# A change to a kernel

A Trainium2 kernel in raw Bass. Each change is traced through the code before it is run; then its result is given, and at the end why.

## The inputs

From the reference program:

~~~python
D_MODEL = 1024
BATCH = 1
SEQ = 512
DEPTH = 1
GRID_W = 64
CTX_LEN = 256
FNET_DIM = 512
FNET_GROUPS = 4
FNET_GROUP_DIM = FNET_DIM // FNET_GROUPS
HG_DIM = 512
HG_HEADS = 4
HG_HEAD_DIM = HG_DIM // HG_HEADS
HG_CHUNK = 16
D_FF = 2816
CONV_K = 3
N_MOD = 6
EPS = 1e-6
OFF_FNET = 0
OFF_Q = OFF_FNET + FNET_DIM
OFF_FF = OFF_Q + HG_DIM
OFF_FB = OFF_FF + HG_DIM
OFF_I = OFF_FB + HG_DIM
OFF_G = OFF_I + HG_DIM
OFF_GA = OFF_G + HG_DIM
OFF_GB = OFF_GA + D_MODEL
IN_DIM = OFF_GB + D_MODEL
DEPTH_2 = 2
N_MIXERS = 2
RET_HEADS = 4
RET_QK_DIM = D_MODEL // RET_HEADS
RET_V_DIM = 2 * D_MODEL // RET_HEADS
RET_CHUNK = 128
DECAY_EXP_FWD = 5.0
DECAY_EXP_BWD = 5.5
ROPE_BASE = 10000.0
CONV_WIDTH = 3
FFN_HIDDEN = -(-8 * D_MODEL // (3 * 256)) * 256
N_RET_LAYERS = (DEPTH_2 + N_MIXERS - 1) // N_MIXERS
N_CONV_LAYERS = DEPTH_2 // N_MIXERS
_drawn_inputs = setup_inputs
def setup_inputs(seed=0):
    out = dict(first_inputs(seed))
    for name, value in second_inputs(seed + 1).items():
        if name != "x":
            out[name + "_2"] = value
    return out
def setup_inputs(seed=0):
    import zlib
    import numpy as np
    out = dict(_drawn_inputs(seed))
    spreads = {}
    factors = {'ctx': 8.0,
     'c_ctx': 8.0,
     'hg_lb': 8.0,
     'hg_onorm_g': 4.394,
     'ffn_conv_b': 8.0,
     'norm_mix_2': 3.888,
     'norm_ffn_2': 6.544,
     'final_norm_2': 2.698}
    for name, (base, spread) in spreads.items():
        noise = np.random.default_rng([zlib.crc32(name.encode()), seed]).standard_normal(out[name].shape)
        drawn = base * np.exp(spread * noise) if base else spread * noise
        out[name] = jnp.asarray(drawn.astype(out[name].dtype))
    for name, factor in factors.items():
        out[name] = (out[name] * factor).astype(out[name].dtype)
    return out
~~~

## The kernel

This version passes the check below. Parts that the changes do not touch are left out, as marked.

~~~python
from contextlib import ExitStack
import numpy as np
import concourse.bass as bass
from concourse import mybir
F32 = mybir.dt.float32
F32R = mybir.dt.float32r
I32 = mybir.dt.int32
ALU = mybir.AluOpType
ACT = mybir.ActivationFunctionType
P = 128
D = 1024
KT = D // P
L, LC = 512, 256
LT, LCT = L // P, LC // P
GRID = 64
ROWS = L // GRID
FF = 2816
HT = FF // P
HEADS = 4
# ... lines 20 to 22 left out
BLK = KT * P
RING = 4
RAW = 2
AHEAD = RING - 1
# ... lines 27 to 32 left out
B_OUT = B_MERGE + 24
B_UP = B_OUT + 8
B_DOWN = B_UP + 2 * HT
B_RET = B_DOWN + HT
# ... lines 37 to 41 left out
B_SD1 = B_SW1 + 2 * HT
N_BLOCKS = B_SD1 + HT
COLS = {}
_at = 0
for _name, _n in [("c", 8), ("c_ctx", 8), ("norm1", 8), ("norm2", 8), ("final1", 8), ("lb0", 4),
                  ("lb1", 4), ("onorm", 4), ("conv", HT * 20), ("ada_b", 144), ("mix", 16),
                  ("ffn", 16), ("final2", 8), ("sconv", 24)]:
    COLS[_name] = _at
    _at += _n
N_COLS = _at
KEYS = LT + LCT
DEC_W = L + (LT - 1) * P
# ... lines 54 to 60 stand in the diff
    def plus(self, n):
        return Block(self.at + n, self.i, self.per)
    def count(self, n=0):
        return self.at + n if self.i is None else self.i * self.per + (self.at + n)
    def loads(self):
        first = 16 * (self.at // RAW + 1)
        return first if self.i is None else self.i * (16 * self.per // RAW) + first
def program(nc, wstream, ada_kn, ada_nk, x_in, ctx1_in, ctx2_in, cols_in, crow_in, ident_in, masks_in,
            dft1_in, dft2_in, rope_in, dec_in, out):
    with ExitStack() as ctx:
        def sem(name):
            return ctx.enter_context(nc.semaphore(name))
# ... lines 73 to 82 left out
        w_raw = [sb(f"w_raw{s}", [P, BLK]) for s in range(RAW)]
        w_hi = [sb(f"w_hi{s}", [P, BLK], F32R) for s in range(RING)]
        w_lo = [sb(f"w_lo{s}", [P, BLK], F32R) for s in range(RING)]
# ... lines 86 to 98 left out
        ones = sb("ones", [P, P])
# ... lines 100 to 117 left out
        std = sb("std", [P, L], F32, r_scr + 4 * KB)
# ... lines 119 to 121 left out
        for n, at in ((1, r_arena + 72 * KB), (2, r_hx + 16 * KB)):
# ... lines 123 to 166 left out
        sgate = [sb(f"sgate{s}", [P, L], F32, r_hc + (88 + 2 * s) * KB) for s in range(2)]
        hidden = [sb(f"hidden{s}", [P, L], F32, r_hc + (92 + 2 * s) * KB) for s in range(2)]
# ... lines 169 to 185 left out
        rsq = [sb(f"rsq{s}", [P, L], F32, r_scr + 2 * KB * s) for s in range(2)]
# ... lines 187 to 196 left out
        bank = [ctx.enter_context(nc.psum_tensor(f"bank{n}", [P, L], F32)) for n in range(8)]
        bx, by = bank[0:2], bank[2:4]
        bn = bank[5]
        bw = bank[6:8]
        rbanks = [by[0], by[1], bx[0], bx[1], bw[0], bw[1]]
        acc = [[bw[0], bank[4]], [bw[1], bn]]
        raw_ready = [sem(f"raw_ready{s}") for s in range(RAW)]
        hi_ready, lo_ready, block_done = sem("hi_ready"), sem("lo_ready"), sem("block_done")
        x_free, y_free = sem("x_free"), sem("y_free")
        ada_in = [sem(f"ada_in{s}") for s in range(2)]
        ada_done = sem("ada_done")
        ada_cols = sem("ada_cols")
        x_landed, ctx_landed = sem("x_landed"), sem("ctx_landed")
        cols_landed, crow_landed, ident_landed = sem("cols_landed"), sem("crow_landed"), sem("ident_landed")
        dft1_landed, dft2_landed, masks_landed = sem("dft1_landed"), sem("dft2_landed"), sem("masks_landed")
        ada0_in = [sem(f"ada0_in{k}") for k in range(KT)]
        consts, crow_silu, scol_ready = sem("consts"), sem("crow_silu"), sem("scol_ready")
        turned, ada0_mm, ada0_rows, ada0_turned, ada0_ready = (
            sem("turned"), sem("ada0_mm"), sem("ada0_rows"), sem("ada0_turned"), sem("ada0_ready"))
        mod_ready = sem("mod_ready")
        lb_ready = sem("lb_ready")
        f_ready, k_ready, v_ready = sem("f_ready"), sem("k_ready"), sem("v_ready")
        kc_level, kc_turned, kd_ready, s0_mm, s_ready = (
            sem("kc_level"), sem("kc_turned"), sem("kd_ready"), sem("s0_mm"), sem("s_ready"))
        gs_ready = sem("gs_ready")
        level_ready, level_mm, chunk_ready = sem("level_ready"), sem("level_mm"), sem("chunk_ready")
        k_gathered = sem("k_gathered")
        k_turned, kd_copied, upd_mm, upd_done = sem("k_turned"), sem("kd_copied"), sem("upd_mm"), sem("upd_done")
        o_mm, o_ready, osq_ready, osum_mm, ostd, orstd, on_ready, yb_f, yb_h, yb_l = (
            sem("o_mm"), sem("o_ready"), sem("osq_ready"), sem("osum_mm"), sem("ostd"), sem("orstd"),
            sem("on_ready"), sem("yb_f"), sem("yb_h"), sem("yb_l"))
        pq_mm, pq_ready, ya_mm, ya_f, ya_h, ya_l = (
            sem("pq_mm"), sem("pq_ready"), sem("ya_mm"), sem("ya_f"), sem("ya_h"), sem("ya_l"))
        m_f, m_h, m_l = sem("m_f"), sem("m_h"), sem("m_l")
        tap_done, silu_done, hid_f, hid_h = sem("tap_done"), sem("silu_done"), sem("hid_f"), sem("hid_h")
# ... lines 232 to 237 stand in the diff
        ro_mm, ro_done, rsum_mm, rstd_s, rstd_r = (
            sem("ro_mm"), sem("ro_done"), sem("rsum_mm"), sem("rstd_s"), sem("rstd_r"))
        ry_t, ry_f, ry_h, ry_l = sem("ry_t"), sem("ry_f"), sem("ry_h"), sem("ry_l")
        sw_h = [sem("sw_h0"), sem("sw_h1")]
        sw_l = [sem("sw_l0"), sem("sw_l1")]
        cpad_zero, cacc_step, cy_f, cy_h, cy_l = (
            sem("cpad_zero"), sem("cacc_step"), sem("cy_f"), sem("cy_h"), sem("cy_l"))
        turned_out, out_copied, out_stored = sem("turned_out"), sem("out_copied"), sem("out_stored")
        class Norm:
            def __init__(self, sems, scratch, n=0, split=0):
                (self.sq_ready, self.summed, self.mm, self.root, self.rec, self.scaled, self.hi, self.lo) = sems
                self.once, self.tiles, self.split_tiles, self.sums = n, KT * n, KT * split, (KT - 2) * n
                self.sq, self.std, self.rstd = scratch
        def norm_sems(name):
            return [sem(f"{name}_{n}") for n in ("sq", "summed", "mm", "root", "rec", "scaled", "hi", "lo")]
# ... lines 253 to 256 left out
        def split_hi(act, b):
            nb = b.plus(AHEAD)
            if nb.at >= N_BLOCKS:
                return
            act.wait_ge(raw_ready[nb.at % RAW], nb.loads())
            if nb.at >= RING:
                act.wait_ge(block_done, nb.count(1 - RING))
            nc.scalar.activation(w_hi[nb.at % RING][:], w_raw[nb.at % RAW][:], ACT.Copy).then_inc(hi_ready, 1)
        def split_lo(dve, b):
            nb = b.plus(AHEAD)
            if nb.at >= N_BLOCKS:
                return
            dve.wait_ge(hi_ready, nb.count(1))
            nc.vector.tensor_tensor(w_lo[nb.at % RING][:], w_raw[nb.at % RAW][:],
                                    w_hi[nb.at % RING][:].bitcast(F32), ALU.subtract).then_inc(lo_ready, 1)
        def ada_load(act, a, i=None, per=0):
# ... lines 273 to 275 left out
            src = ada_nk[a] if i is None else ada_nk[bass.ds(n, 1)].rearrange("o p n -> (o p) n")
            act.dma_start(ada_raw[a % 2][:], src).then_inc(ada_in[a % 2], 16)
        def ada_reduce(dve, a, row, i=None, per=0, row_c=None):
# ... lines 279 to 292 left out
            if i is None:
                dst, bcol = ada[:, a:a + 1], cols[:, bias:bias + 1]
            else:
                dst, bcol = ada[:, bass.ds(n, 1)], cols[:, bass.ds(n + (COLS["ada_b"] + 16), 1)]
# ... lines 297 to 311 left out
        def square(act, nm, j, src, n=L):
# ... lines 313 to 340 left out
        def norm_lo(dve, nm, src, n, gain, shift, dst_hi, dst_lo):
# ... lines 342 to 348 left out
            for j in range(KT):
                if j >= 2:
                    dve.wait_ge(nm.lo, nm.tiles + j - 1)
                nc.vector.scalar_tensor_tensor(out=tnorm[j % 2][:, :n], in0=src[:, j, :], scalar=gain(j),
                                               in1=nm.rstd[:, :n], op0=ALU.mult, op1=ALU.mult).then_inc(nm.scaled, 1)
# ... lines 354 to 357 left out
        def rms_dve(dve, nm, gain):
            norm_rec(dve, nm)
            dve.wait_ge(nm.rec, nm.once + 1)
            for j in range(KT):
                nc.vector.scalar_tensor_tensor(out=res[:, j, :], in0=res[:, j, :], scalar=gain(j), in1=rstd[:],
                                               op0=ALU.mult, op1=ALU.mult).then_inc(nm.lo, 1)
# ... lines 364 to 377 left out
        def decay_keys(k_of, t_in, l, t_out):
# ... lines 379 to 382 left out
            if t_out is not None:
                t = t_in.rearrange("p (b h) -> p b h", h=2)
                ins = nc.vector.tensor_tensor(t_out, t[:, :, 0], t[:, :, 1], ALU.mult)
            return ins
        def decay_queries(c, t_in, l):
            bwd, fwd = (hq[:, c, d].rearrange("p h n -> p (h n)") for d in range(2))
            nc.vector.tensor_tensor(halves(fwd, l, True), halves(fwd, l, True), half_decay(t_in, 1, l, False), ALU.mult)
            nc.vector.tensor_tensor(halves(bwd, l, False), halves(bwd, l, False), half_decay(t_in, 0, l, True), ALU.mult)
        S_ENTER_F = [s_init[:, 0]] + [hk[:, c, 0] for c in range(LT - 1)]
        S_ENTER_B = [hk[:, c + 1, 1] for c in range(LT - 1)] + [s_init[:, 1]]
        UPDATES = [(0, 0), (LT - 1, 1), (1, 0), (LT - 2, 1), (2, 0), (LT - 3, 1)]
        JX = {"turn": 0, "gates": 8, "q": 16, "merge": 28, "up": 44, "turn2": 88, "ret": 96, "sw0": 96 + 10 * HEADS}
        JX["cin"] = JX["sw0"] + HT
# ... lines 396 to 402 stand in the diff
        JY["sw1"] = JY["cout"] + 8
        JY["sd1"] = JY["sw1"] + HT
        JY["end"] = JY["sd1"] + 8
        def before(base_count, i, per):
            return base_count if i is None else i * per + base_count
        def per_head(i, m, n):
# ... lines 409 to 415 stand in the diff
            return bx[job % 2]
        def take_y(pe, job, i=None, per=0):
            if job >= 2:
                pe.wait_ge(y_free, before(job - 1, i, per))
            return by[job % 2]
        def down_jobs(first_block):
            for ct in range(KT):
                yield ct, [(Block(first_block + (ct * HT + k) // KT), (ct * HT + k) % KT, k) for k in range(HT)]
        block = ctx.enter_context(nc.Block())
        @block.sync
        def _(sp):
# ... lines 427 to 430 left out
            for k in range(KT):
                sp.dma_start(ada_w0[:, k, :], ada_kn[k]).then_inc(ada0_in[k], 16)
                if k == KT // 2:
                    for s in range(RAW):
                        sp.dma_start(w_raw[s][:], wstream[s]).then_inc(raw_ready[s], 16)
# ... lines 436 to 439 left out
            with sp.Fori(0, N_BLOCKS // RAW - 1) as i:
                for s in range(RAW):
                    n = i * RAW + (s + RAW)
                    sp.wait_ge(lo_ready, i * RAW + (s + 1))
# ... lines 444 to 457 left out
        def hidden_down_pe(pe, first_block, job0, hid_ready, ready0, beside):
            for ct, tiles in down_jobs(first_block):
                dst = take_y(pe, job0 + ct)
# ... lines 461 to 500 left out
        def square_pe(pe, first_block, jy, m_hi_, m_lo_, ready):
            for j in range(KT):
                b = Block(first_block + j)
                dst = take_y(pe, jy + j)
# ... lines 505 to 511 left out
        def values_pe(pe, b0, dsts, i=None, per=0):
# ... lines 513 to 528 left out
        def _(pe):
# ... lines 530 to 599 left out
            for c0 in (0, 2):
                for r in range(LEVELS + 1):
                    for c in (c0, c0 + 1):
# ... lines 603 to 605 left out
                        for h in range(HEADS):
                            dst = bw[c % 2][:, h * P:(h + 1) * P]
# ... lines 608 to 640 left out
            def o_pe(c):
                if c >= 2:
                    pe.wait_ge(osq_ready, c - 1)
                for h in range(HEADS):
                    dst = bw[c % 2][:, h * P:(h + 1) * P]
# ... lines 646 to 685 left out
            with pe.Fori(0, 2) as i:
                for u in range(4):
                    for kind in range(2):
                        b = Block(B_MERGE + 3 * u + kind, i, 12)
                        dst = take_x(pe, JX["merge"] + 2 * u + kind, i, 8)
                        pe.wait_ge(lo_ready, b.count(1))
# ... lines 692 to 696 left out
                    pe.wait_ge(lo_ready, b.count(1))
                    pe.wait_ge(ya_l, HEADS)
                    pe.wait_ge(yb_l, LT)
                    for br, (yh, yl) in enumerate(((ya_hi, ya_lo), (yb_hi, yb_lo))):
                        dst = take_y(pe, JY["merge"] + 2 * u + br, i, 8)
# ... lines 702 to 715 left out
            def context_pe(job):
                if job == 0:
                    pe.wait_ge(ctx2_landed, 16)
                if job < 4:
                    for j in (2 * job, 2 * job + 1):
                        dst = take_x(pe, JX["turn2"] + j)
                        for t in range(LCT):
                            ins = nc.tensor.transpose(dst[:, t * P:(t + 1) * P], ctx2_tok[:, t, j * P:(j + 1) * P], ident[:])
                        ins.then_inc(turned2, 1)
                if job == 5:
                    norm_pe(pe, nmc, LC, bank[4])
            hidden_down_pe(pe, B_DOWN, JY["down"], hid_l, 2, context_pe)
            norm_pe(pe, nf1, L, bn)
            norm_pe(pe, nmx, L, bn)
            def wo_pe(b0, jy, i, ready):
                for n in range(4):
# ... lines 732 to 738 stand in the diff
                            wh, wl = wtile(b, HEADS * u + k)
                            ins = three(dst[:], [(wh, wl, ry_hi[:, k, :], ry_lo[:, k, :])], k == 0, k == HEADS - 1)
                        ins.then_inc(wo_half if u == 0 else block_done, 1)
            def head_pe(i):
                b0, jx, jy, ob, oy = head_blocks(i)
                if i is None:
# ... lines 745 to 751 stand in the diff
                        ins = three(dst[:], [(wh, wl, hx_hi[:, k, :], hx_lo[:, k, :])], k == 0, k == KT - 1)
                    if n >= 2:
                        dc = take_x(pe, jx + n - 2, i, 10)
                        if i is None:
                            pe.wait_ge(nmc.lo, nmc.tiles + KT)
                        for k in range(KT):
                            wh, wl = wtile(b, k)
# ... lines 759 to 774 stand in the diff
                for n in range(4):
                    b = Block(b0 + ob + 8 + n, i, 16)
                    if n < 2:
                        pe.wait_ge(rv_l, per_head(i, KEYS, n + 3))
                    dst = take_x(pe, jx + 2 + n, i, 10)
                    pe.wait_ge(lo_ready, b.count(1))
                    for k in range(KT):
                        wh, wl = wtile(b, k)
                        ins = three(dst[:], [(wh, wl, hx_hi[:, k, :], hx_lo[:, k, :])], k == 0, k == KT - 1)
                    ins.then_inc(block_done, 1)
                pe.wait_ge(rv_l, per_head(i, KEYS, KEYS))
                for e in range(HEADS):
                    dst = take_x(pe, jx + 6 + e, i, 10)
                    for s in range(KEYS):
                        if e == 0:
                            pe.wait_ge(sc_l, per_head(i, KEYS, s + 1))
                        cut = slice(e * P, (e + 1) * P)
# ... lines 792 to 803 stand in the diff
            wo_pe(B_SW0 - 4, JY["sw0"] - 8, None, lambda k: HEADS * (HEADS - 1) + k)
            norm_pe(pe, nffn0, L, bn)
            swiglu_pe(pe, B_SW0, JX["sw0"], JY["sw0"], nffn0)
            hidden_down_pe(pe, B_SD0, JY["sd0"], sw_l[0], 0, none)
            norm_pe(pe, nmix1, L, bn)
            def cin_job(u, kind):
                return (Block(B_CIN + 3 * u + kind), take_x(pe, JX["cin"] + 2 * u + kind) if kind < 2 else
                        take_y(pe, JY["cin"] + u))
# ... lines 812 to 831 left out
        def swiglu_act(act, w, first_block, jx, jy, ada0_at):
            with act.Fori(0, HT // 2) as i:
                for u in range(2):
# ... lines 835 to 838 left out
                    act.wait_ge(block_done, b.count(1))
                    act.wait_ge(lo_ready, b.count(AHEAD - 1))
                    nc.scalar.activation(sw[u][:], bx[(jx + u) % 2][:], ACT.Silu).then_inc(x_free, 1)
# ... lines 842 to 844 left out
                    act.wait_ge(y_free, before(jy + u + 1, i, 2))
# ... lines 846 to 871 left out
        def _(act):
# ... lines 873 to 922 left out
            for t in range(LT + LCT):
                dst = v_x[:, t, :] if t < LT else v_c[:, t - LT, :]
# ... lines 925 to 981 left out
            for c in range(LT):
                for n in (2 * c, 2 * c + 1):
                    act.wait_ge(pq_mm, n + 1)
                    nc.scalar.activation(pq[:, n // 2, 2 * (n % 2):2 * (n % 2) + 2, :].rearrange("p g n -> p (g n)"),
                                         by[n % 2][:], ACT.Copy).then_inc(pq_ready, 1)
# ... lines 987 to 989 left out
                nc.scalar.activation(yb_hi[:, :, c * P:(c + 1) * P],
                                     yt[c % 2][:].rearrange("p (h n) -> p h n", h=HEADS), ACT.Copy).then_inc(yb_h, 1)
            for g in range(HEADS):
                act.wait_ge(ya_mm, g + 1)
                nc.scalar.activation(ya_hi[:, g, :], bw[g % 2][:], ACT.Copy).then_inc(ya_h, 1)
            act.wait_ge(yb_l, LT)
            act.wait_ge(ya_l, HEADS)
            with act.Fori(0, 2) as i:
                for u in range(4):
                    for kind in range(2):
# ... lines 1000 to 1002 left out
                        act.wait_ge(block_done, b.count(1))
                        nc.scalar.activation((gate_a if kind == 0 else gate_b)[u % 2][:], bx[kind][:], ACT.Sigmoid)\
                            .then_inc(x_free, 1)
# ... lines 1006 to 1009 left out
                    nc.scalar.activation(m_hi[:, bass.ds(i * 4 + u, 1), :].rearrange("p o n -> p (o n)"), mt[u % 2][:],
                                         ACT.Copy).then_inc(m_h, 1)
# ... lines 1012 to 1016 left out
            def conv_in(i, s, at):
                for k in range(2):
                    b = Block(B_UP + 2 * (at + s) + k, i, 4)
                    split_hi(act, b)
                    act.wait_ge(block_done, b.count(1))
                    act.wait_ge(hid_l, before(at + s + 1, i, 2))
                    cw = COLS["conv"] + 20 * (at + s) + 10 * k
                    centre, bias = ((cols[:, bass.ds(i * 40 + (cw + t), 1)] if i is not None else
                                     cols[:, cw + t:cw + t + 1]) for t in (4, 9))
                    src = bx[k][:].rearrange("p (r c) -> p r c", r=ROWS)
# ... lines 1027 to 1034 stand in the diff
                nc.scalar.activation(dst, hidden[s][:], ACT.Copy).then_inc(hid_h, 1)
            nc.scalar.activation(table_col[:], eps_col[:], ACT.Silu)
            conv_in(None, 0, 0)
            with act.Fori(0, HT // 2 - 1) as i:
                conv_in(i, 1, 0)
                conv_out(i, 0, 0)
                conv_in(i, 0, 2)
                conv_out(i, 1, 0)
            conv_in(None, 1, HT - 2)
            conv_out(None, 0, HT - 2)
            conv_out(None, 1, HT - 2)
            def context_act(job):
                if job < 4:
                    for j in (2 * job, 2 * job + 1):
                        act.wait_ge(turned2, j + 1)
                        nc.scalar.activation(ctx2_t[:, j, :], bx[j % 2][:, :LC], ACT.Copy).then_inc(x_free, 1)
                if job == 4:
                    for j in range(KT):
                        act.wait_ge(x_free, JX["turn2"] + j + 1)
# ... lines 1054 to 1059 left out
            act.wait_ge(block_done, B_RET)
            norm_root(act, nf1, L, bn)
# ... lines 1062 to 1065 left out
            norm_root(act, nmx, L, bn)
            norm_hi(act, nmx, L, lambda j: ada[:, 32 + j:33 + j], hx_hi)
            norm_hi(act, nmc, LC, lambda j: ada_c[:, j:j + 1], hc_hi)
            act.wait_ge(nmc.lo, nmc.tiles + KT)
            def head_act(i):
                b0, jx, jy, ob, oy = head_blocks(i)
                a0 = 48 if i is None else 56
# ... lines 1073 to 1079 stand in the diff
                    act.wait_ge(rot_f, per_head(i, 4, n + 1))
                    nc.scalar.activation((rq_hi if n < 2 else rk_hi)[:, n % 2, :L], rot[n % 2][:], ACT.Copy)\
                        .then_inc(rot_h, 1)
                for n in range(4):
                    b = Block(b0 + n, i, 16)
                    if n >= 1 or i is None:
# ... lines 1086 to 1089 left out
                    if n >= 2:
                        act.wait_ge(block_done, b.count(1))
                        nc.scalar.activation(rk_hi[:, n - 2, L:], bx[n % 2][:, :LC], ACT.Copy).then_inc(kc_h, 1)
                rotated_hi(3)
                if i is not None:
                    for n in range(4):
                        split_hi(act, Block(b0 + 4 + n, i, 16))
                for n in range(4):
                    split_hi(act, Block(b0 + ob + 4 + n, i, 16))
                    ada_load(act, a0 + n + 5, i, 8)
                act.wait_ge(block_done, Block(b0 + ob + 7, i, 16).count(1))
                for t in range(KEYS):
                    nc.scalar.activation(rv_hi[:, t, :], rbanks[t][:], ACT.Copy).then_inc(rv_h, 1)
                for n in range(4):
                    b = Block(b0 + ob + 8 + n, i, 16)
# ... lines 1105 to 1122 stand in the diff
                    nc.scalar.activation(ry_hi[:, e, :], rt[e % 2][:], ACT.Copy).then_inc(ry_h, 1)
            head_act(None)
            with act.Fori(0, HEADS - 1) as i:
                head_act(i)
            for n in range(4):
                if n >= 1:
                    split_hi(act, Block(B_SW0 - 4 + n))
                    for j in (2 * n - 2, 2 * n - 1):
                        act.wait_ge(y_free, JY["sw0"] - 8 + j + 1)
                        square(act, nffn0, j, res)
            for j in (KT - 2, KT - 1):
                act.wait_ge(y_free, JY["sw0"] - 8 + j + 1)
# ... lines 1135 to 1143 left out
            with act.Fori(0, 2) as i:
                for u in range(4):
                    for kind in range(2):
                        b = Block(B_CIN + 3 * u + kind, i, 12)
                        split_hi(act, b)
                        act.wait_ge(block_done, b.count(1))
                        nc.scalar.activation((cb if kind == 0 else cc)[u % 2][:], bx[kind][:], ACT.Copy)\
                            .then_inc(x_free, 1)
# ... lines 1152 to 1154 left out
                    nc.scalar.activation(cy_hi[:, bass.ds(i * 4 + u, 1), :].rearrange("p o n -> p (o n)"), cacc[u % 2][:],
                                         ACT.Copy).then_inc(cy_h, 1)
# ... lines 1157 to 1218 left out
        def _(dve):
# ... lines 1220 to 1279 left out
            for c0 in (0, 2):
# ... lines 1281 to 1283 left out
                for r in range(LEVELS + 1):
                    for c in (c0, c0 + 1):
# ... lines 1286 to 1289 left out
                        src = bw[c % 2][:].rearrange("p (h n) -> p h n", h=HEADS)
# ... lines 1291 to 1338 left out
            with dve.Fori(0, 2) as i:
                for u in range(4):
# ... lines 1341 to 1343 left out
                    dve.wait_ge(block_done, Block(B_MERGE + 3 * u + 2, i, 12).count(1))
                    dve.wait_ge(x_free, before(JX["merge"] + 2 * u + 2, i, 8))
                    nc.vector.tensor_tensor(gate_a[u % 2][:], gate_a[u % 2][:], by[0][:], ALU.mult).then_inc(y_free, 1)
                    nc.vector.tensor_tensor(gate_b[u % 2][:], gate_b[u % 2][:], by[1][:], ALU.mult).then_inc(y_free, 1)
                    dve.wait_ge(y_free, before(JY["merge"] + 2 * u + 2, i, 8))
                    nc.vector.tensor_tensor(mt[u % 2][:], gate_a[u % 2][:], gate_b[u % 2][:], ALU.add).then_inc(m_f, 1)
# ... lines 1350 to 1352 left out
                    nc.vector.tensor_tensor(m_lo[:, ms, :].rearrange("p o n -> p (o n)"), mt[u % 2][:],
                                            m_hi[:, ms, :].rearrange("p o n -> p (o n)").bitcast(F32),
                                            ALU.subtract).then_inc(m_l, 1)
            dve.wait_ge(ada_cols, 32)
            square_dve(dve, B_OUT, JY["out"], lambda j: ada[:, j:j + 1], n2)
            def modulation(at, gain_at, count, v=0, src=None):
                s = ada if src is None else src
                nc.vector.scalar_tensor_tensor(out=mod_a[:, v, :], in0=s[:, at:at + 8], scalar=1.0,
                                               in1=cols[:, gain_at:gain_at + 8], op0=ALU.add,
                                               op1=ALU.mult).then_inc(mod_ready, 1)
                dve.wait_ge(mod_ready, count)
            modulation(16, COLS["norm2"], 3)
            dve.wait_ge(y_free, JY["out"] + 8)
# ... lines 1366 to 1368 left out
            with dve.Fori(0, HT // 2) as i:
                for s in range(2):
                    dve.wait_ge(x_free, before(JX["up"] + 2 * s + 2, i, 4))
                    for n, (k, t) in enumerate(TAPS):
                        if n >= 2:
                            dve.wait_ge(tap_done, before(16 * s + n - 1, i, 32))
                        cw = i * 40 + (COLS["conv"] + 20 * s + 10 * k + t)
                        grid = acc[s][k][:].rearrange("p (r c) -> p r c", r=ROWS)
# ... lines 1377 to 1386 stand in the diff
                    for j in range(KT):
                        add_square(dve, nmc, j, LC)
                if job == 6:
                    norm_rec(dve, nmc, LC)
            down_dve(dve, B_DOWN, JY["down"], lambda j: ada[:, 24 + j:25 + j], nf1,
                     lambda n: ada_reduce(dve, 32 + n, ROW_C2, row_c=ROW_CTX2) if n < 16 else None, context_dve)
            dve.wait_ge(y_free, JY["down"] + 8)
# ... lines 1394 to 1405 left out
            def wo_dve(b0, jy, i, head0, split_from=0, nm=None):
                for n in range(4):
                    b = Block(b0 + n, i, 16)
                    if n >= split_from:
                        split_lo(dve, b)
                    for u in range(2):
                        j = 2 * n + u
                        if u == 0:
                            dve.wait_ge(wo_half, before(4 * head0 + n + 1, i, 4))
                        else:
                            dve.wait_ge(block_done, b.count(1))
                        nc.vector.scalar_tensor_tensor(out=res[:, j, :], in0=by[u][:], scalar=ada[:, 48 + j:49 + j],
                                                       in1=res[:, j, :], op0=ALU.mult, op1=ALU.add)\
                            .then_inc(y_free, 1)
# ... lines 1420 to 1426 stand in the diff
                b0, jx, jy, ob, oy = head_blocks(i)
                a0 = 48 if i is None else 56
                def rotated_lo(n):
                    dve.wait_ge(rot_h, per_head(i, 4, n + 1))
                    hi, lo = (t[:, n % 2, :L] for t in ((rq_hi, rq_lo) if n < 2 else (rk_hi, rk_lo)))
                    nc.vector.tensor_tensor(lo, rot[n % 2][:], hi.bitcast(F32), ALU.subtract).then_inc(rot_l, 1)
                for n in range(4):
                    b = Block(b0 + n, i, 16)
                    if n >= 1 or i is None:
# ... lines 1436 to 1442 stand in the diff
                                    for at in (0, ROWS))
                    else:
                        cos, sin = (rope[:, at:at + GRID].rearrange("p (o c) -> p o c", o=1).to_broadcast([P, ROWS, GRID])
                                    for at in (2 * ROWS, 2 * ROWS + GRID))
                    nc.vector.tensor_tensor(own, src, cos, ALU.mult)
# ... lines 1448 to 1460 stand in the diff
                        rotated_lo(n - 1)
# ... lines 1462 to 1468 stand in the diff
                for t in range(KEYS):
                    dve.wait_ge(rv_h, per_head(i, KEYS, t + 1))
                    nc.vector.tensor_tensor(rv_lo[:, t, :], rbanks[t][:], rv_hi[:, t, :].bitcast(F32), ALU.subtract)\
                        .then_inc(rv_l, 1)
                dve.wait_ge(dec_landed, per_head(i, 16, 16))
                def scores_lo(s):
                    dve.wait_ge(sc_h, per_head(i, KEYS, s + 1))
                    nc.vector.tensor_tensor(rsc_lo[:, s, :], rt[s % 2][:], rsc_hi[:, s, :].bitcast(F32), ALU.subtract)\
                        .then_inc(sc_l, 1)
                for s in range(KEYS):
                    dve.wait_ge(sc_mm, per_head(i, KEYS, s + 1))
                    if s == 2:
                        split_lo(dve, Block(b0 + ob + 8, i, 16))
                    if s >= 2:
                        dve.wait_ge(sc_l, per_head(i, KEYS, s - 1))
# ... lines 1484 to 1496 stand in the diff
                dve.wait_ge(rstd_r, per_head(i, 1, 1))
                dve.wait_ge(ro_done, per_head(i, HEADS, HEADS))
                dve.wait_ge(x_free, before(jx + 6, i, 10))
                def gated_lo(e):
                    dve.wait_ge(ry_f, per_head(i, HEADS, e + 1))
                    dve.wait_ge(ry_h, per_head(i, HEADS, e + 1))
                    nc.vector.tensor_tensor(ry_lo[:, e, :], rt[e % 2][:], ry_hi[:, e, :].bitcast(F32), ALU.subtract)\
                        .then_inc(ry_l, 1)
                for e in range(HEADS):
                    if e >= 2:
                        dve.wait_ge(ry_l, per_head(i, HEADS, e - 1))
                    nc.vector.tensor_tensor(rt[e % 2][:], ro[:, e, :], rstd[:], ALU.mult).then_inc(ry_t, 1)
                    dve.wait_ge(ry_t, per_head(i, HEADS, e + 1))
                    nc.vector.tensor_tensor(rt[e % 2][:], rt[e % 2][:], rg[:, e, :], ALU.mult).then_inc(ry_f, 1)
# ... lines 1511 to 1513 left out
                dve.wait_ge(ry_l, per_head(i, HEADS, HEADS))
# ... lines 1515 to 1527 left out
            dve.wait_ge(y_free, JY["sd0"] + 8)
# ... lines 1529 to 1534 left out
            with dve.Fori(0, 2) as i:
                for u in range(4):
# ... lines 1537 to 1539 left out
                    dve.wait_ge(block_done, Block(B_CIN + 3 * u + 2, i, 12).count(1))
                    dve.wait_ge(x_free, before(JX["cin"] + 2 * u + 2, i, 8))
                    nc.vector.tensor_tensor(cpad[s][:, 1:L + 1], cc[s][:], by[u % 2][:], ALU.mult).then_inc(y_free, 1)
                    dve.wait_ge(y_free, before(JY["cin"] + u + 1, i, 4))
# ... lines 1544 to 1554 left out
                    nc.vector.tensor_tensor(cacc[s][:], cacc[s][:], cb[s][:], ALU.mult).then_inc(cy_f, 1)
# ... lines 1556 to 1558 left out
                    nc.vector.tensor_tensor(cy_lo[:, ms, :].rearrange("p o n -> p (o n)"), cacc[s][:],
                                            cy_hi[:, ms, :].rearrange("p o n -> p (o n)").bitcast(F32),
                                            ALU.subtract).then_inc(cy_l, 1)
            square_dve(dve, B_COUT, JY["cout"], lambda j: ada[:, 96 + j:97 + j], nffn1)
            modulation(112, COLS["ffn"] + 8, 8)
            dve.wait_ge(y_free, JY["cout"] + 8)
# ... lines 1565 to 1569 left out
            dve.wait_ge(y_free, JY["sd1"] + 8)
            rms_dve(dve, nf2, lambda j: col("final2", j))
        @block.gpsimd
        def _(pool):
            pool.wait_ge(n2.lo, n2.tiles + KT)
            for s in range(2):
# ... lines 1576 to 1602 stand in the diff
        return w.reshape(r // P, P, n // cols, cols).transpose(2, 1, 0, 3)
    def tall(w):
        r, n = w.shape
        t = w.reshape(r // P, P, n // P, P).transpose(2, 0, 1, 3).reshape(-1, KT, P, P)
        return t.transpose(0, 2, 1, 3)
    def rows(w):
# ... lines 1609 to 1619 left out
    ret, w_o = inputs["ret_w_qkvg_2"][0], inputs["ret_w_o_2"][0]
# ... lines 1621 to 1700 left out
~~~

## The check

Each version is built for the chip and then run in the instruction-level simulator with its race detector on. The run must end, and the outputs must be finite and agree with the reference within bounds. A version can fail by a data race, a semaphore race, a deadlock, NaN or inf, wrong values, a read of memory that it has not written, or a refusal by the build. The simulator fills memory that was never written with NaN and refuses most reads of bytes that still belong to an earlier tile.

## Change 1, to the kernel above

~~~diff
--- before.py
+++ after.py
@@ -54,7 +54,6 @@
 DEC_N = DEC_W + LCT * L
 ROW_C2, ROW_C, ROW_CTX2 = range(3)
 TAPS = [(k, t) for t in range(9) if t != 4 for k in range(2)]
-GATE_TAPS = len(TAPS) - 1
 class Block:
     def __init__(self, at, i=None, per=0):
         self.at, self.i, self.per = at, i, per
@@ -232,6 +231,7 @@
         hid_l = sem("hid_l")
         ctx2_landed, turned2, rope_landed, dec_landed = (
             sem("ctx2_landed"), sem("turned2"), sem("rope_landed"), sem("dec_landed"))
+        rot_p, ro_sum = sem("rot_p"), sem("ro_sum")
         rot_f, rot_h, rot_l, kc_h = sem("rot_f"), sem("rot_h"), sem("rot_l"), sem("kc_h")
         rv_h, rv_l, sc_mm, sc_h, sc_l = sem("rv_h"), sem("rv_l"), sem("sc_mm"), sem("sc_h"), sem("sc_l")
         wo_half = sem("wo_half")
@@ -396,7 +396,7 @@
         JX["sw1"] = JX["cin"] + 16
         JX["end"] = JX["sw1"] + HT
         JY = {"turn": 0, "gates": 8, "merge": 16, "out": 32, "down": 40, "ret": 48,
-              "sw0": 48 + 18 * HEADS}
+              "sw0": 48 + 16 * HEADS}
         JY["sd0"] = JY["sw0"] + HT
         JY["cin"] = JY["sd0"] + 8
         JY["cout"] = JY["cin"] + 8
@@ -409,7 +409,7 @@
             return n if i is None else i * m + (m + n)
         def head_blocks(i):
             return ((B_RET, JX["ret"], JY["ret"], 0, 0) if i is None else
-                    (B_RET + 12, JX["ret"] + 10, JY["ret"] + 10, 4, 8))
+                    (B_RET + 12, JX["ret"] + 10, JY["ret"] + 8, 4, 8))
         def take_x(pe, job, i=None, per=0):
             if job >= 2:
                 pe.wait_ge(x_free, before(job - 1, i, per))
@@ -732,7 +732,7 @@
                     b = Block(b0 + n, i, 16)
                     pe.wait_ge(lo_ready, b.count(1))
                     for u in range(2):
-                        dst = take_y(pe, jy + 2 * n + u, i, 18)
+                        dst = take_y(pe, jy + 2 * n + u, i, 16)
                         for k in range(HEADS):
                             if n == 0 and u == 0:
                                 pe.wait_ge(ry_l, ready(k + 1))
@@ -745,7 +745,7 @@
                     pair_pe(pe, nmx, [(Block(b0 + n), take_y(pe, jy + n)) for n in range(2)])
                 for n in range(2 if i is None else 0, 4):
                     b = Block(b0 + n, i, 16)
-                    dst = take_y(pe, jy + n, i, 18)
+                    dst = take_y(pe, jy + n, i, 16) if n < 2 else bw[n - 2]
                     pe.wait_ge(lo_ready, b.count(1))
                     for k in range(KT):
                         wh, wl = wtile(b, k)
@@ -759,16 +759,17 @@
                             ins = three(dc[:, :LC], [(wh, wl, hc_hi[:, k, :], hc_lo[:, k, :])], k == 0, k == KT - 1)
                     ins.then_inc(block_done, 1)
                 if i is not None:
-                    wo_pe(b0 + 4, jy + 4, i, lambda k: before(k, i, HEADS))
+                    wo_pe(b0 + 4, jy + 2, i, lambda k: before(k, i, HEADS))
                 pe.wait_ge(x_free, before(jx + 2, i, 10))
-                pe.wait_ge(y_free, before(jy + oy + 4, i, 18))
+                pe.wait_ge(y_free, before(jy + oy + 2, i, 16))
+                pe.wait_ge(rot_p, per_head(i, 2, 2))
                 values_pe(pe, b0 + ob + 4, rbanks, i, 16)
                 pe.wait_ge(rot_l, per_head(i, 4, 4))
                 pe.wait_ge(x_free, before(jx + 2, i, 10))
                 for s in range(KEYS):
                     if s < 2:
                         pe.wait_ge(rv_l, per_head(i, KEYS, s + 1))
-                    dst = take_y(pe, jy + oy + 4 + s, i, 18)
+                    dst = take_y(pe, jy + oy + 2 + s, i, 16)
                     ins = three(dst[:], [(rk_hi[:, dt, s * P:(s + 1) * P], rk_lo[:, dt, s * P:(s + 1) * P],
                                           rq_hi[:, dt, :], rq_lo[:, dt, :]) for dt in range(2)], True, True)
                     ins.then_inc(sc_mm, 1)
@@ -792,12 +793,10 @@
                         ins = three(dst[:], [(rv_hi[:, s, cut], rv_lo[:, s, cut], rsc_hi[:, s, :], rsc_lo[:, s, :])],
                                     s == 0, s == KEYS - 1)
                     ins.then_inc(ro_mm, 1)
-                    if e >= 1:
-                        pe.wait_ge(x_free, before(jx + 6 + e, i, 10))
-                        nc.tensor.matmul(bn[:], ones[:], rsq[(e - 1) % 2][:], start=(e == 1), stop=False)\
-                            .then_inc(rsum_mm, 1)
+                pe.wait_ge(ro_sum, per_head(i, 2, 2))
+                nc.tensor.matmul(bn[:], ones[:], std[:], start=True, stop=False)
                 pe.wait_ge(x_free, before(jx + 10, i, 10))
-                nc.tensor.matmul(bn[:], ones[:], rsq[(HEADS - 1) % 2][:], start=False, stop=True).then_inc(rsum_mm, 1)
+                nc.tensor.matmul(bn[:], ones[:], rsq[1][:], start=False, stop=True).then_inc(rsum_mm, 1)
             head_pe(None)
             with pe.Fori(0, HEADS - 1) as i:
                 head_pe(i)
@@ -1027,8 +1026,10 @@
                     nc.scalar.activation(zpad[s][k][:, 1:ROWS + 1, 1:GRID + 1], src, ACT.Copy)
                     nc.scalar.activation(acc[s][k][:], bx[k][:], ACT.Identity, scale=centre, bias=bias).then_inc(x_free, 1)
             def conv_out(i, s, at):
-                act.wait_ge(tap_done, before(16 * (at + s) + GATE_TAPS, i, 32))
-                nc.scalar.activation(sgate[s][:], acc[s][0][:], ACT.Silu).then_inc(silu_done, 1)
+                act.wait_ge(tap_done, before(16 * (at + s) + 15, i, 32))
+                nc.scalar.activation(sgate[s][:], acc[s][0][:], ACT.Silu)
+                act.wait_ge(tap_done, before(16 * (at + s) + 16, i, 32))
+                nc.scalar.activation(hidden[s][:], acc[s][1][:], ACT.Copy).then_inc(silu_done, 1)
                 act.wait_ge(hid_f, before(at + s + 1, i, 2))
                 dst = hid_hi[:, at + s, :] if i is None else \
                     hid_hi[:, bass.ds(i * 2 + (at + s), 1), :].rearrange("p o n -> p (o n)")
@@ -1073,7 +1074,7 @@
                 if i is None:
                     act.wait_ge(ada_done, 48)
                 else:
-                    act.wait_ge(y_free, before(jy, i, 18))
+                    act.wait_ge(y_free, before(jy, i, 16))
                 src = dec_in[0] if i is None else dec_in[bass.ds(i + 1, 1)].rearrange("o p n -> (o p) n")
                 act.dma_start(dec[:], src).then_inc(dec_landed, 16)
                 def rotated_hi(n):
@@ -1105,18 +1106,18 @@
                     split_hi(act, b)
                     if n == 0:
                         for s in range(KEYS):
-                            act.wait_ge(y_free, before(jy + oy + 5 + s, i, 18))
+                            act.wait_ge(y_free, before(jy + oy + 3 + s, i, 16))
                             nc.scalar.activation(rsc_hi[:, s, :], rt[s % 2][:], ACT.Copy).then_inc(sc_h, 1)
                     act.wait_ge(block_done, b.count(1))
                     nc.scalar.activation(rg[:, n, :], bx[n % 2][:], ACT.Silu).then_inc(x_free, 1)
                 for e in range(HEADS):
                     act.wait_ge(ro_mm, per_head(i, HEADS, e + 1))
                     nc.scalar.activation(ro[:, e, :], bx[e % 2][:], ACT.Copy).then_inc(ro_done, 1)
-                    if e >= 2:
-                        act.wait_ge(rsum_mm, per_head(i, HEADS, e - 1))
-                    nc.scalar.activation(rsq[e % 2][:], bx[e % 2][:], ACT.Square).then_inc(x_free, 1)
+                    if e == 3:
+                        act.wait_ge(ro_sum, per_head(i, 2, 1))
+                    nc.scalar.activation((std if e == 0 else rsq[e % 2])[:], bx[e % 2][:], ACT.Square).then_inc(x_free, 1)
                 split_hi(act, Block(b0 + ob + 12, i, 16))
-                act.wait_ge(rsum_mm, per_head(i, HEADS, HEADS))
+                act.wait_ge(rsum_mm, per_head(i, 1, 1))
                 nc.scalar.activation(std[:], bn[:], ACT.Sqrt, scale=1.0 / L, bias=eps_col[:]).then_inc(rstd_s, 1)
                 for e in range(HEADS):
                     act.wait_ge(ry_f, per_head(i, HEADS, e + 1))
@@ -1377,10 +1378,6 @@
                         nc.vector.scalar_tensor_tensor(
                             out=grid, in0=zpad[s][k][:, t // 3:t // 3 + ROWS, t % 3:t % 3 + GRID],
                             scalar=cols[:, bass.ds(cw, 1)], in1=grid, op0=ALU.mult, op1=ALU.add).then_inc(tap_done, 1)
-                    dve.wait_ge(tap_done, before(16 * s + 16, i, 32))
-                    dve.wait_ge(silu_done, before(s + 1, i, 2))
-                    dve.wait_ge(hid_l, before(s + 1, i, 2))
-                    nc.vector.tensor_tensor(hidden[s][:], sgate[s][:], acc[s][1][:], ALU.mult).then_inc(hid_f, 1)
             dve.wait_ge(lo_ready, B_DOWN + AHEAD)
             def context_dve(job):
                 if job == 4:
@@ -1420,7 +1417,7 @@
                         if nm is not None and u == 1:
                             add_square(dve, nm, j - 3)
                             add_square(dve, nm, j - 2)
-                dve.wait_ge(y_free, before(jy + 8, i, 18))
+                dve.wait_ge(y_free, before(jy + 8, i, 16))
                 if nm is not None:
                     add_square(dve, nm, KT - 2)
             def head_dve(i):
@@ -1436,7 +1433,7 @@
                         split_lo(dve, b)
                     ada_reduce(dve, a0 + n, ROW_C2, i, 8)
                     dve.wait_ge(block_done, b.count(1))
-                    src, ht = by[n % 2][:].rearrange("p (r c) -> p r c", r=ROWS), n % 2
+                    src, ht = (by if n < 2 else bw)[n % 2][:].rearrange("p (r c) -> p r c", r=ROWS), n % 2
                     own, other = (t[:].rearrange("p (r c) -> p r c", r=ROWS) for t in rt)
                     if ht == 0:
                         cos, sin = (rope[:, at:at + ROWS].rearrange("p (r o) -> p r o", o=1).to_broadcast([P, ROWS, GRID])
@@ -1448,13 +1445,16 @@
                     for h0, h1 in ((0, 64), (64, 128)):
                         to = 64 - h0
                         ins = nc.vector.tensor_tensor(other[to:to + 64], src[h0:h1], sin[h0:h1], ALU.mult)
-                    ins.then_inc(y_free, 1)
+                    ins.then_inc(y_free if n < 2 else rot_p, 1)
                     if n >= 2:
                         dve.wait_ge(kc_h, per_head(i, 2, n - 1))
                         nc.vector.tensor_tensor(rk_lo[:, n - 2, L:], bx[n % 2][:, :LC],
                                                 rk_hi[:, n - 2, L:].bitcast(F32), ALU.subtract).then_inc(x_free, 1)
                         dve.wait_ge(rot_l, per_head(i, 4, n - 1))
-                    dve.wait_ge(y_free, before(jy + n + 1, i, 18))
+                    if n < 2:
+                        dve.wait_ge(y_free, before(jy + n + 1, i, 16))
+                    else:
+                        dve.wait_ge(rot_p, per_head(i, 2, n - 1))
                     nc.vector.tensor_tensor(rot[n % 2][:], rt[0][:], rt[1][:], ALU.add).then_inc(rot_f, 1)
                     dve.wait_ge(rot_f, per_head(i, 4, n + 1))
                     if n >= 1:
@@ -1462,7 +1462,7 @@
                 rotated_lo(3)
                 if i is not None:
                     dve.wait_ge(ada_cols, 56)
-                    wo_dve(b0 + 4, jy + 4, i, 0)
+                    wo_dve(b0 + 4, jy + 2, i, 0)
                 for n in range(4):
                     split_lo(dve, Block(b0 + ob + 4 + n, i, 16))
                     ada_reduce(dve, a0 + 4 + n, ROW_C2, i, 8)
@@ -1484,13 +1484,18 @@
                     w = (LT - 1 - s) * P if s < LT else DEC_W + (s - LT) * L
                     nc.vector.tensor_tensor(rt[s % 2][:], by[s % 2][:], dec[:, w:w + L], ALU.mult).then_inc(y_free, 1)
                     if s >= 1:
-                        dve.wait_ge(y_free, before(jy + oy + 4 + s, i, 18))
+                        dve.wait_ge(y_free, before(jy + oy + 2 + s, i, 16))
                         scores_lo(s - 1)
-                dve.wait_ge(y_free, before(jy + oy + 4 + KEYS, i, 18))
+                dve.wait_ge(y_free, before(jy + oy + 2 + KEYS, i, 16))
                 scores_lo(KEYS - 1)
                 for n in range(1, 4):
                     split_lo(dve, Block(b0 + ob + 8 + n, i, 16))
                 split_lo(dve, Block(b0 + ob + 12, i, 16))
+                for e in (1, 2):
+                    dve.wait_ge(x_free, before(jx + 7 + e, i, 10))
+                    if e == 2:
+                        dve.wait_ge(ro_sum, per_head(i, 2, 1))
+                    nc.vector.tensor_tensor(std[:], std[:], rsq[e % 2][:], ALU.add).then_inc(ro_sum, 1)
                 dve.wait_ge(sc_l, per_head(i, KEYS, KEYS))
                 dve.wait_ge(rstd_s, per_head(i, 1, 1))
                 nc.vector.reciprocal(rstd[:], std[:]).then_inc(rstd_r, 1)
@@ -1576,27 +1581,34 @@
                 nc.gpsimd.memset(zpad[s][0][:], 0.0)
                 nc.gpsimd.memset(zpad[s][1][:], 0.0).then_inc(hid_l, 1)
             pool.wait_ge(lo_ready, B_UP + AHEAD)
-            def split_pair(i, at):
-                for k in range(2):
-                    nb = Block(B_UP + 2 * at + k + AHEAD, i, 4)
-                    pool.wait_ge(hi_ready, nb.count(1))
-                    nc.gpsimd.tensor_tensor(w_lo[nb.at % RING][:], w_raw[nb.at % RAW][:],
-                                            w_hi[nb.at % RING][:].bitcast(F32), ALU.subtract).then_inc(lo_ready, 1)
+            def split(i, u):
+                nb = Block(B_UP + u + AHEAD, i, 4)
+                pool.wait_ge(hi_ready, nb.count(1))
+                nc.gpsimd.tensor_tensor(w_lo[nb.at % RING][:], w_raw[nb.at % RAW][:],
+                                        w_hi[nb.at % RING][:].bitcast(F32), ALU.subtract).then_inc(lo_ready, 1)
+            def gated(i, s, at):
+                pool.wait_ge(silu_done, before(at + s + 1, i, 2))
+                nc.gpsimd.tensor_tensor(hidden[s][:], sgate[s][:], hidden[s][:], ALU.mult).then_inc(hid_f, 1)
             def hidden_lo(i, s, at):
+                pool.wait_ge(hid_f, before(at + s + 1, i, 2))
                 pool.wait_ge(hid_h, before(at + s + 1, i, 2))
                 hi, lo = (h[:, at + s, :] if i is None else
                           h[:, bass.ds(i * 2 + (at + s), 1), :].rearrange("p o n -> p (o n)")
                           for h in (hid_hi, hid_lo))
                 nc.gpsimd.tensor_tensor(lo, hidden[s][:], hi.bitcast(F32), ALU.subtract).then_inc(hid_l, 1)
-            split_pair(None, 0)
+            split(None, 0)
+            split(None, 1)
             with pool.Fori(0, HT // 2 - 1) as i:
-                split_pair(i, 1)
-                hidden_lo(i, 0, 0)
-                split_pair(i, 2)
-                hidden_lo(i, 1, 0)
-            split_pair(None, HT - 1)
-            hidden_lo(None, 0, HT - 2)
-            hidden_lo(None, 1, HT - 2)
+                for s in range(2):
+                    split(i, 2 + 2 * s)
+                    gated(i, s, 0)
+                    split(i, 3 + 2 * s)
+                    hidden_lo(i, s, 0)
+            split(None, 2 * HT - 2)
+            split(None, 2 * HT - 1)
+            for s in range(2):
+                gated(None, s, HT - 2)
+                hidden_lo(None, s, HT - 2)
 def stream_blocks(inputs):
     def tiles(w, cols=P):
         r, n = w.shape
~~~

### Trace

1. The diff, hunk by hunk.
- `GATE_TAPS` is removed; it was 16 − 1 = 15.
- Semaphores `rot_p` and `ro_sum` are added.
- `JY["sw0"]` and `head_blocks` change: 18 y jobs per head become 16, and the loop base becomes `ret`+8.
- `wo_pe`: period 16.
- `head_pe`: projections n=2,3 go to `bw[n-2]`; the `wo_pe` and score offsets shift by 2; a `rot_p` wait is added.
- `head_pe` end: four `rsq` matmuls into `bn` become two, from `std` and `rsq[1]`.
- `conv_out` (ACT): copies `acc[s][1]` to `hidden[s]`; `silu_done` moves to that copy.
- `head_act`: y offsets change; the square for e=0 goes to `std`; a `ro_sum` wait is added at e=3; the `rsum_mm` count becomes 1.
- DVE conv: the gating multiply is removed.
- `wo_dve`/`head_dve`: offsets change, `bw` is the source for n≥2, `rot_p` is added, and two adds into `std` increment `ro_sum`.
- Pool: splits come one at a time, and `gated` is added.

2. Job arithmetic. Head None uses y jobs 0,1 and then scores 2..7, eight in all from 48. A loop head has base 56: jobs 0,1, wo at 2..9, scores at `jy + oy + 2` = 10..15, sixteen in all. The total is 48+8+48 = 104 = `JY["sw0"] - 8`, where the last `wo_pe` starts. All bases are even, so `by[job % 2]` agrees with `by[u]` and `by[s % 2]`. ACT waits `jy + oy + 3 + s`: 51 for s=0 in head None, the count after the first score read. The `dec` reload waits `before(jy, i, 16)` = 56 at i=0, all of head None's reads. These counts agree.

3. Is `bw` free when n=2,3 write it? The last head used `bw[0]` and `bw[1]` as `rbanks[4]` and `rbanks[5]`. PE waited `rv_l` to KEYS before the output matmuls, after ACT and DVE had read both banks. For head None the conv accumulators lived there; PE waited `hid_l` before the down projection, and each `hid_l` it waited for follows `hid_f` and `silu_done`, hence ACT's accumulator reads. The next overwrite is `values_pe`, behind `pe.wait_ge(rot_p, per_head(i, 2, 2))`: 2 in head None, 4 at i=0, 8 at i=2. DVE increments it twice per head, after its reads of each bank. That line closes it.

4. Conv accumulators. `TAPS` alternates k, so tap 15 is the last of k=0 and tap 16 the last of k=1. Waits for pair 20 are 335 and 336; DVE at i=10, s=0 reaches 320+15 and 320+16. ACT's Silu reads `acc[s][0]` while DVE may still write `acc[s][1]`, a different bank. The Copy then waits for all taps. ACT may read PSUM, and Pool touches only SBUF. No bank conflict is found.

5. `hidden[s]` reuse and `sgate`. The two memsets raise `hid_l` to 2. `conv_in` of pair p waits p+1, so pair p−2 has finished `hidden_lo`: pair 2 waits 3, pair 21 waits 22. `conv_out` of the same pair follows on ACT, so the Copy overwrites dead bytes. `sgate` has no increment of its own, but the later Copy carries `silu_done`; the Trainium skill says the ScalarE queue is strict FIFO. Pool waits `hid_f` before it reads its own product in `hidden_lo`.

6. Does Pool's new order stall? Units 0,1 come first, then 2..5 at i=0, 38..41 at i=9, then 42,43. At i=0 unit 2 needs ACT's `conv_in` of pair 1, k=0. `gated` of pair 0 needs ACT past all of that `conv_in`, whose k=1 needs raw block B_UP+6 (lo of B_UP+4, unit 1) and PE block B_UP+3 (unit 0), both done. Unit 3 then has its hi. `hidden_lo` gives `hid_l` 3, which `conv_in` of pair 2 wants. A middle trip repeats this. At the end units 42,43 follow `conv_in` of pair 21, and `lo_ready` reaches B_DOWN+3. No cycle here.

7. The sum of squares as data. ACT writes e0 to `std`, e1 to `rsq[1]`, e2 to `rsq[0]`, and e3 to `rsq[1]` after one add. DVE waits `x_free` jx+8 and jx+9 (two context jobs, four gate jobs, then e=1 and e=2). PE multiplies `std`, then `rsq[1]` with the stop. The arithmetic covers e0+e1+e2+e3, and `rsum_mm` on the last matmul guards the Sqrt overwrite of `std`, since the skill says matmuls complete in program order.

8. The order of those waits, in head None. Can DVE reach its first add before ACT needs it? ACT, in order: `split_hi` for ob+8..11, then e=0..3 with `if e == 3: act.wait_ge(ro_sum, per_head(i, 2, 1))`, then `split_hi(act, Block(b0 + ob + 12, i, 16))`. DVE, in order: `split_lo` for ob+9..11, then `split_lo(dve, Block(b0 + ob + 12, i, 16))`, then the adds that increment `ro_sum`.

9. `split_lo` of block B_RET+12 has nb = B_RET+15 and runs `dve.wait_ge(hi_ready, nb.count(1))`, that is B_RET+16. `hi_ready` rises by one per `split_hi`, in block order. ACT's split for B_RET+11 takes it to B_RET+15. The one that supplies B_RET+16 is `split_hi` of B_RET+12, placed after the e loop. No skip applies, as nb is far below `N_BLOCKS`.

10. Could another engine release it? `ro_sum` is incremented only by the DVE adds. Pool's printed work ended with the conv. PE finishes the e loop's matmuls: e=3 needs only `x_free` from e=1, so ACT does reach e=3 and stop. PE then waits `ro_sum` 2. ACT waits on `ro_sum` 1, DVE on `hi_ready` B_RET+16. In the earlier version ACT's e loop waited only on PE's `rsum_mm`, so DVE's position after that split did no harm. The cycle does not depend on timing.

11. Weighing. The renumbering, the `bw` move and the Pool gating close. The retention sum makes a certain circular wait between ACT and DVE in the first head, before `std` is used. No earlier fault was found. The forecast is a deadlock: ACT at e=3 before its `split_hi`, DVE at the matching `split_lo` before its first `ro_sum` increment.

Verdict before the run: it deadlocks (chance of passing: 2 in 100).

### Result

The version deadlocked.

~~~text
DeadlockException: Deadlock detected!
simulate(): machine quiescent with 16 timeline(s) still parked — deadlock:
  Core 0: ACT waits for DVE, DVE waits for ACT.
  The program has branches, so an instruction said to be still to come may never run.
  Core 0: ACT is stuck at I-8457 (Activation, kernel.py:1118): ro_sum (Sem183) is 0 and must be >= 1. DVE I-11254 (TensorTensor, kernel.py:1498) would add 1, but comes 1 instruction after I-11252, where DVE is stuck; 3 more instructions would add to it.
  Core 0: DVE is stuck at I-11252 (TensorTensor, kernel.py:270): hi_ready (Sem102) is 137 and must be >= 138. ACT I-8460 (Activation, kernel.py:264) would add 1, but comes 2 instructions after I-8457, where ACT is stuck; 88 more instructions would add to it.
  Core 0: SP is stuck at I-12715 (FusedRegOps, just before kernel.py:444): lo_ready (Sem103) is 137 and must be >= 138. DVE I-11252 (TensorTensor, kernel.py:270) would add 1, but DVE is stuck at it; 88 more instructions would add to it.
  Core 0: P
~~~

## Trying a fix

Steps 8 to 10 found it: ACT at ro_sum 0 of 1 (I-8457) and DVE at hi_ready 137 of 138 (I-11252) hold each other; SP's lo_ready wait only follows. The repair must put DVE's adds before `split_lo` of `b0 + ob + 12`; no add needs that split.

~~~diff
--- before.py
+++ after.py
@@ -1491,5 +1491,4 @@
                 for n in range(1, 4):
                     split_lo(dve, Block(b0 + ob + 8 + n, i, 16))
-                split_lo(dve, Block(b0 + ob + 12, i, 16))
                 for e in (1, 2):
                     dve.wait_ge(x_free, before(jx + 7 + e, i, 10))
@@ -1497,4 +1496,5 @@
                         dve.wait_ge(ro_sum, per_head(i, 2, 1))
                     nc.vector.tensor_tensor(std[:], std[:], rsq[e % 2][:], ALU.add).then_inc(ro_sum, 1)
+                split_lo(dve, Block(b0 + ob + 12, i, 16))
                 dve.wait_ge(sc_l, per_head(i, KEYS, KEYS))
                 dve.wait_ge(rstd_s, per_head(i, 1, 1))
~~~

The adds wait only for ACT's squares e=1 and e=2, which precede ACT's ro_sum wait, so ACT reaches `split_hi` and then DVE its `split_lo`. The split's low half is for the next stretch of blocks; no output matmul needs it. Counts and spaces stay. The risk is a later fault hidden by the stop, such as a left-out tile that overlaps `std`, which is now written earlier in the head. Chance of passing: 85 in 100.

The patched version passed the check.

The check passes, so the circular wait is gone and no later fault shows in the simulator; the patched version was not run on a chip. The patch cures the fault with one move: the sum keeps its form and only the low split comes later. "The adds wait only for ACT's squares" is not exact: the second also waits for the first through `ro_sum`. "The repair must put DVE's adds before `split_lo`" is too strong. Only the first add has to come before it to release ACT. Moving ACT's `split_hi` of `b0 + ob + 12` ahead of its e loop would break the cycle too, since ACT has by then waited for the `block_done` count that this split needs (not run). No run tested the change's other hunks alone.

## Why change 1 failed

The code gives the rule: two in-order queues stop when each waits for an increment placed later on the other. In the earlier kernel ACT's e loop waited for PE's `ro_mm` and `rsum_mm`, and the `sc_l` and `rv_l` behind these came before DVE's split. The Trainium skill's page on debugging hangs names unsatisfiable semaphore waits as a cause, so a chip would hang too (not run).

The trace in hindsight. The forecast was right, and steps 8 to 10 decided it.

Step 10 is false where it says "waited only on PE's `rsum_mm`": the earlier loop also had `act.wait_ge(ro_mm, per_head(i, HEADS, e + 1))`. Both come from PE, so the conclusion holds.

Step 3 rested partly on left-out lines, the `hid_l` wait inside `hidden_down_pe`. The pass of the patched version gives no sign of trouble in the renumbering, the `bw` move or the Pool gating.

Step 11 is wrong where it says "before `std` is used": ACT's square for e=0 has written `std` before ACT stops at e=3. What has not happened is the first add that reads it.

To carry over. When a change makes one queue wait on an increment from another, list what the first places after that wait and what the other places before that increment. Look for a wait on the other queue, ahead of the increment, on something that the first queue issues only after its own wait, directly or through a third queue.
